# A change to a kernel

A Trainium2 kernel in Tile. Each change is traced through the code before it is run; then its result is given, and at the end why.

## The inputs

From the reference program:

~~~python
D_MODEL = 1024
BATCH = 1
SEQ = 256
DEPTH = 2
CTX_LEN = 256
GRID_W = 64
BLOCK = 128
HEAD_DIM = 64
ROPE_THETA = 10000.0
EPS = 1e-6
ML_HEADS = 4
ML_DIM = 128
ML_WIDTH = ML_HEADS * ML_DIM
WIN_Q_HEADS = 8
WIN_KV_HEADS = 2
WINDOW = 128
WIN_WIDTH = WIN_Q_HEADS * HEAD_DIM
WIN_KV_WIDTH = WIN_KV_HEADS * HEAD_DIM
GLB_Q_HEADS = 8
GLB_KV_HEADS = 2
GLB_WIDTH = GLB_Q_HEADS * HEAD_DIM
GLB_KV_WIDTH = GLB_KV_HEADS * HEAD_DIM
N_BRANCH = 3
BRANCH_WIDTH = 512
D_FF = ((8 * D_MODEL + 3 * 256 - 1) // (3 * 256)) * 256
SPLITS = (ML_WIDTH, ML_WIDTH, ML_WIDTH, ML_WIDTH, 2 * ML_HEADS, 2 * ML_HEADS,
          WIN_WIDTH, WIN_KV_WIDTH, WIN_KV_WIDTH,
          GLB_WIDTH, GLB_KV_WIDTH, GLB_KV_WIDTH,
          N_BRANCH * D_MODEL)
D_IN = sum(SPLITS)
ML_F_OFF = 4 * ML_WIDTH + 2 * ML_HEADS
kernel_name = 'hybrid_mlstm_swa_axial_gqa_dit'
_drawn_inputs = setup_inputs
def setup_inputs(seed: int = 0) -> dict:
    key = jax.random.key(seed)
    ks = jax.random.split(key, 24)
    f32 = jnp.float32
    def lin(k, shape, fan_in):
        return jax.random.normal(k, shape, f32) * fan_in ** -0.5
    def gain(k, shape):
        return 1.0 + 0.05 * jax.random.normal(k, shape, f32)
    b_in = 0.02 * jax.random.normal(ks[8], (DEPTH, D_IN), f32)
    f_bias = 3.0 + 3.0 * jax.random.uniform(ks[9], (DEPTH, 2 * ML_HEADS), f32)
    b_in = b_in.at[:, ML_F_OFF:ML_F_OFF + 2 * ML_HEADS].set(f_bias)
    return {
        'x': jax.random.normal(ks[0], (BATCH, SEQ, D_MODEL), f32),
        'c': jax.random.normal(ks[1], (BATCH, D_MODEL), f32),
        'ctx': jax.random.normal(ks[2], (BATCH, CTX_LEN, D_MODEL), f32),
        'c_ctx': jax.random.normal(ks[3], (D_MODEL,), f32),
        'w_mod': lin(ks[4], (DEPTH, D_MODEL, 6 * D_MODEL), D_MODEL),
        'b_mod': 0.02 * jax.random.normal(ks[5], (DEPTH, 6 * D_MODEL), f32),
        'norm1_g': gain(ks[6], (DEPTH, D_MODEL)),
        'w_in': lin(ks[7], (DEPTH, D_MODEL, D_IN), D_MODEL),
        'b_in': b_in,
        'ml_norm_g': gain(ks[10], (DEPTH, ML_HEADS, ML_DIM)),
        'win_sink': jax.random.normal(ks[11], (DEPTH, WIN_Q_HEADS), f32),
        'qn_g': gain(ks[12], (DEPTH, HEAD_DIM)),
        'kn_g': gain(ks[13], (DEPTH, HEAD_DIM)),
        'w_br': lin(ks[14], (DEPTH, N_BRANCH, BRANCH_WIDTH, D_MODEL), BRANCH_WIDTH),
        'w_o': lin(ks[15], (DEPTH, D_MODEL, D_MODEL), D_MODEL),
        'norm2_g': gain(ks[16], (DEPTH, D_MODEL)),
        'w_ff1': lin(ks[17], (DEPTH, D_MODEL, D_FF), D_MODEL),
        'w_ff3': lin(ks[18], (DEPTH, D_MODEL, D_FF), D_MODEL),
        'w_ff2': lin(ks[19], (DEPTH, D_FF, D_MODEL), D_FF),
        'final_g': gain(ks[20], (D_MODEL,)),
    }
def setup_inputs(seed=0):
    import zlib
    import numpy as np
    out = dict(_drawn_inputs(seed))
    spreads = {}
    factors = {'ml_norm_g': 4.197, 'win_sink': 8.0, 'qn_g': 8.0, 'kn_g': 8.0}
    for name, (base, spread) in spreads.items():
        noise = np.random.default_rng([zlib.crc32(name.encode()), seed]).standard_normal(out[name].shape)
        drawn = base * np.exp(spread * noise) if base else spread * noise
        out[name] = jnp.asarray(drawn.astype(out[name].dtype))
    for name, factor in factors.items():
        out[name] = (out[name] * factor).astype(out[name].dtype)
    return out
~~~

## The kernel

This version passes the check below. Parts that the changes do not touch are left out, as marked.

~~~python
from contextlib import ExitStack, nullcontext
import numpy as np
import concourse.bacc as bacc
import concourse.bass as bass
import concourse.tile as tile
from concourse import mybir
from concourse.bass_utils import run_bass_kernel_spmd
F32 = mybir.dt.float32
F32R = mybir.dt.float32r
AF = mybir.ActivationFunctionType
ALU = mybir.AluOpType
I32 = mybir.dt.int32
BF16 = mybir.dt.bfloat16
PSUM = bass.MemoryType.PSUM
AHEAD = 2
RS_MAGIC, RS_B, RS_C = float(0x5F1FFFF9), 2.38924456, 0.703952253
RS_K = 0.5 * RS_C
D = 1024
SEQ = 256
CTX = 256
T = SEQ + CTX
DEPTH = 2
NKB = 8
HD = 64
EPS = 1e-6
WINDOW = 128
GRID_W = 64
NH = 4
DFF = 2816
NFF = DFF // 128
THIRDS = ((0, 8), (8, 8), (16, 6))
NEG = -1.0e30
B_Q, B_K, B_V, B_O = 0, 4, 8, 12
B_WQ, B_WK, B_WV = 16, 20, 21
B_GQ, B_GK, B_GV = 22, 26, 27
B_G = 28
NW_IN = 52
B_IF = NW_IN
NB_IN = NW_IN + 1
C_ID, C_ONE, C_BD, C_MOD, C_COS, C_SIN = 0, 128, 129, 131, 133, 389
C_MA, C_MB, C_SUM, C_STRIP, C_IFS = 645, 773, 901, 965, 1028
NCST = 1156
P_BIN = 0
P_BMOD = P_BIN + 2 * NB_IN
P_N1 = P_BMOD + 2 * 48
P_N2 = P_N1 + 16
P_FG = P_N2 + 16
P_MLG = P_FG + 8
P_QN = P_MLG + 8
P_KN = P_QN + 2
P_SINK = P_KN + 2
P_C = P_SINK + 16
NSP = P_C + 16
LATE = {2: 4, 5: 4}
MOD1 = 12
LATE0 = 8
EARLY = (1, 2, 3, 4, 5, 5, 5, 5)
WARM = (30, 10, 0, 0, 0, 0, 0, 0, 0)
FFN_MODS, OUT_MODS = 2, 6
URGENT = 50
MSB = ((2, 3), (0, 1))
class Blank:
    def __getattr__(self, _):
        return self
    def __call__(self, *args, **kwargs):
        return self
    def __getitem__(self, _):
        return self
class Net:
    def __init__(self, nc, tc, es, io, out, plan=None):
        self.nc, self.tc, self.io, self.out = nc, tc, io, out
        self.n = 0
        self.plan, self.used, self.sent, self.ready, self.ahead = plan, [], 0, {}, 0
        pool = lambda name, bufs, **kw: es.enter_context(tc.tile_pool(name=name, bufs=bufs, **kw))
        self.cp = pool("cp", 1)
        self.pools = {
            "wraw": pool("wraw", 5), "wlo": pool("wlo", 8), "whi": pool("whi", 8),
            "hx": pool("hx", 16), "m": pool("m", 9), "y": pool("y", 16), "wk": pool("wk", 5), "pt": pool("pt", 4),
            "q": pool("q", 19), "n": pool("n", 3), "g": pool("g", 2), "h": pool("h", 6),
            "sm": pool("sm", 12), "sn": pool("sn", 6), "sc": pool("sc", 8),
        }
        for name, bufs in (("mm", 3), ("s", 2), ("tr", 2), ("acc", 1)):
            self.pools[name] = pool(name, bufs, space=PSUM)
        self.cst = self.cp.tile([128, NCST], F32, name="cst")
        self.sp = self.cp.tile([128, NSP], F32, name="sp")
        self.X = self.cp.tile([128, NKB, T], F32, name="X")
        self.hb = self.cp.tile([128, 2, NW_IN - B_O], F32, name="hb")
        self.b1 = self.cp.tile([128, 8], F32, name="b1")
        self.gk = self.cp.tile([128, 52], F32, name="gk")
        self.gqb = self.cp.tile([128, 8], F32, name="gqb")
        self.hmg = self.cp.tile([128, 8], F32, name="hmg")
        self.nsk = self.cp.tile([128, 16], F32, name="nsk")
        self.sel = self.cp.tile([128, 64], F32R, name="sel")
        self.sel2 = self.cp.tile([128, 8], F32R, name="sel2")
        self.dup = self.cp.tile([128, 48], F32, name="dup")
        self.low = self.cp.tile([128, 1], F32, name="low")
        self.ident = self.cst[:, C_ID:C_ID + 128]
        self.ones = self.cst[:, C_ONE:C_ONE + 1]
        self.bd = self.cst[:, C_BD:C_BD + 2]
        self.cos = self.cst[:, C_COS:C_COS + 256]
        self.sin = self.cst[:, C_SIN:C_SIN + 256]
    def t(self, tag, shape, dt=F32):
        self.n += 1
        return self.pools[tag].tile(shape, dt, tag=tag, name=f"{tag}{self.n}")
    def big(self, tag, dt=F32):
        return self.t(tag, [128, 512], dt)
    def mm(self, out, a, b, start, stop):
        self.nc.tensor.matmul(out, a, b, start=start, stop=stop)
    def mm3(self, out, ah, al, bh, bl, start, stop):
        self.mm(out, ah, bh, start, False)
        self.mm(out, ah, bl, False, False)
        self.mm(out, al, bh, False, stop)
    def split_weights(self, hi, lo, raw, src):
        self.nc.sync.dma_start(raw, src)
        self.split(hi, lo, raw)
    def weights(self, name, idx, kb=8, width=128):
        key = (name, idx, kb, width)
        self.used.append(key)
        if self.plan is None:
            return [(self.nc, self.nc)] * (kb * 128 // width)
        while self.sent < min(len(self.plan), len(self.used) + self.ahead):
            k = self.plan[self.sent]
            self.ready[k] = self.fetch(*k)
            self.sent += 1
        return self.ready.pop(key)
    def fetch(self, name, idx, kb, width):
        n = kb * 128
        w = []
        for c in range(0, n, 512):
            m = min(512, n - c)
            raw, hi, lo = self.big("wraw"), self.big("whi", F32R), self.big("wlo", F32R)
            self.split_weights(hi[:, :m], lo[:, :m], raw[:, :m], self.io[name][idx][:, c:c + m])
            w += [(hi[:, k:k + width], lo[:, k:k + width]) for k in range(0, m, width)]
        return w
    def weights_halves(self, name, idx, tag):
        w = []
        for c in range(2):
            raw = self.big("pt")
            hi = self.big(tag, F32R)
            lo = self.big(tag, F32R)
            self.split_weights(hi, lo, raw, self.io[name][idx][:, 512 * c:512 * c + 512])
            w += [(hi[:, 128 * k:128 * k + 128], lo[:, 128 * k:128 * k + 128]) for k in range(4)]
        return w
    def gemm(self, ps, w, xs, c0, c1, koff=0):
        for k, (xh, xl) in enumerate(xs):
            hi, lo = w[koff + k]
            self.mm3(ps[:, :c1 - c0], hi, lo, xh[:, c0:c1], xl[:, c0:c1], k == 0, k == len(xs) - 1)
    def gemms(self, pss, ws, xs, c0, c1):
        for k, (xh, xl) in enumerate(xs):
            for ps, w in zip(pss, ws):
                self.mm3(ps[:, :c1 - c0], w[k][0], w[k][1], xh[:, c0:c1], xl[:, c0:c1], k == 0, k == len(xs) - 1)
    def split(self, hi, lo, x):
        nc = self.nc
        nc.scalar.activation(out=hi, in_=x, func=AF.Copy)
        return nc.vector.tensor_tensor(out=lo, in0=x, in1=hi.bitcast(F32), op=ALU.subtract)
    def rms_columns(self, parts, n, inv, cols, nc_):
        nc = self.nc
        nt = n // 128
        w = nt * nc_
        pa = self.big("tr")
        for b in range(nt):
            for i, p in enumerate(parts):
                self.mm(pa[:, b * nc_:b * nc_ + nc_], p[:, 128 * b:128 * b + 128], cols, i == 0, i == len(parts) - 1)
        return self.rsqrt(pa[:, :w], inv, *[self.t("sn", [128, 8])[:, :w] for _ in range(3)])
    def rsqrt(self, x, inv, ms, y, t):
        nc = self.nc
        nc.vector.tensor_scalar(out=ms, in0=x, scalar1=inv, scalar2=EPS, op0=ALU.mult, op1=ALU.add)
        nc.vector.tensor_scalar(out=y.bitcast(I32), in0=ms.bitcast(I32), scalar1=-0.5, scalar2=RS_MAGIC,
                                op0=ALU.mult, op1=ALU.add)
        nc.vector.tensor_tensor(out=t, in0=ms, in1=y, op=ALU.mult)
        nc.vector.tensor_tensor(out=t, in0=t, in1=y, op=ALU.mult)
        nc.vector.scalar_tensor_tensor(out=y, in0=t, scalar=-RS_B, in1=y, op0=ALU.add, op1=ALU.mult)
        nc.vector.scalar_tensor_tensor(out=t, in0=ms, scalar=RS_C * RS_C, in1=y, op0=ALU.mult, op1=ALU.mult)
        nc.vector.tensor_tensor(out=t, in0=t, in1=y, op=ALU.mult)
        nc.vector.scalar_tensor_tensor(out=y, in0=t, scalar=-3.0, in1=y, op0=ALU.add, op1=ALU.mult)
        return y
    def inv_rms(self, parts, n, inv, cols, nc_, tag):
        nt = n // 128
        y = self.rms_columns(parts, n, inv, cols, nc_)
        pr = self.big(tag)
        for b in range(nt):
            for g in range(nc_):
                m = 128 // nc_
                self.mm(pr[g * m:g * m + m, 128 * b:128 * b + 128],
                        y[:, b * nc_ + g:b * nc_ + g + 1].to_broadcast([128, m]), self.ident, True, True)
        return pr[:, :n]
    def setup(self):
# ... lines 188 to 209 left out
        self.m1 = self.cp.tile([128, 80, 2], F32, name="m1")
        self.m2 = self.cp.tile([128, 48, 2], F32, name="m2")
        late = [self.m1[:, 8 * i:8 * i + 8, :] for i in range(10)]
        self.mod = [[self.cp.tile([128, 8, 2], F32, name=f"mod{i}") for i in range(2)] + late[:4], late[4:]]
    def mod_rows(self, g):
# ... lines 215 to 224 left out
        mr = self.t("h", [128, 256])
        nc.scalar.activation(out=mr, in_=pm[:, :256], func=AF.Copy)
        self.pending.append((g, mr, self.sel_out[:, 4 * g:4 * g + 4]))
    def mod_finish(self, keep=0):
        while len(self.pending) > keep:
            self.mod_columns(*self.pending.pop(0))
    def mod_dve_start(self):
        self.cb = [[self.big("q") for _ in range(2)] for _ in range(2)]
        for v in range(2):
            for c in range(2):
                t = self.cb[v][c]
                self.nc.sync.dma_start(t, self.io["cc"][v:v + 1, 512 * c:512 * c + 512].to_broadcast([128, 512]))
                self.nc.scalar.activation(out=t, in_=t, func=AF.Silu)
    def mod_dve(self, blk):
        nc = self.nc
        for c in range(2):
            raw = self.big("q")
            nc.sync.dma_start(raw, self.io["w_mod1"][blk][:, 512 * c:512 * c + 512])
            junk = self.t("h", [128, 512], BF16)
            sums = (self.m1[:, blk], self.m2[:, blk if blk < 32 else blk - 32])
            for v in range(2):
                nc.vector.scalar_tensor_tensor(out=junk if v == 0 else raw, in0=raw, scalar=1.0, in1=self.cb[v][c],
                                               op0=ALU.mult, op1=ALU.mult, accum_out=sums[c][:, v:v + 1])
# ... lines 248 to 263 left out
    def urgent(self, k):
        return nullcontext() if self.plan is None else self.tc.high_priority(k)
    def after(self, ins):
        return nullcontext() if self.plan is None else self.tc.issue_after(getattr(ins, "ins", ins))
    def mod_upto(self, end):
        for blk in range(self.mods, end):
            self.mod_dve(blk)
            if blk + 1 in (24, 32, 80):
                self.mod_dve_end({24: 0, 32: 24, 80: 32}[blk + 1], blk + 1)
        self.mods = max(self.mods, end)
    def mod_columns(self, g, mr, pt):
        nc = self.nc
        for c in range(2):
            self.mm(pt[:, 2 * c:2 * c + 2], mr[:, 128 * c:128 * c + 128], self.cst[:, C_MOD:C_MOD + 2], True, True)
        nc.vector.tensor_scalar(out=self.mod[0][0][:, g, :], in0=pt[:, 0:2],
                                scalar1=self.sp[:, P_BMOD + g:P_BMOD + g + 1], scalar2=None, op0=ALU.add)
        nc.vector.tensor_scalar(out=self.mod[0][1][:, g, :], in0=pt[:, 2:4], scalar1=self.b1[:, g:g + 1],
                                scalar2=self.gk[:, g:g + 1], op0=ALU.add, op1=ALU.mult)
    def sumsq(self, parts, j, c0, c1, on_dve=False):
        nc = self.nc
        n = c1 - c0
# ... lines 285 to 292 left out
        else:
            parts.append(sq)
    def stream_rstd(self, parts, n, tag="acc"):
        return self.inv_rms(parts, n, 1.0 / D, self.ones, 1, tag)
    def new_hx(self):
        return [(self.big("hx", F32R), self.big("hx", F32R)) for _ in range(NKB)]
    def make_hx(self, hx, l, sh, sc, j, c0, c1, r, roff):
        nc = self.nc
        u = self.t("h", [128, 256])[:, :c1 - c0] if c1 - c0 <= SEQ else self.big("wk")
        nc.vector.tensor_tensor(out=u, in0=self.X[:, j, c0:c1], in1=r[:, c0 - roff:c1 - roff], op=ALU.mult)
        self.modulate(hx, l, sh, sc, j, c0, c1, u)
        return u
    def modulate(self, hx, l, sh, sc, j, c0, c1, u):
        for v, (a, b) in enumerate(((0, SEQ), (SEQ, T))):
            a, b = max(a, c0), min(b, c1)
            if a < b:
                self.nc.scalar.activation(out=u[:, a - c0:b - c0], in_=u[:, a - c0:b - c0], func=AF.Identity,
                                               scale=self.mod[l][sc][:, j, v:v + 1], bias=self.mod[l][sh][:, j, v:v + 1])
        self.split(hx[j][0][:, c0:c1], hx[j][1][:, c0:c1], u)
    def bias(self, l, blk):
        c = P_BIN + l * NB_IN + blk
        return self.sp[:, c:c + 1]
    def hbias(self, l, blk):
        return self.hb[:, l, blk - B_O:blk - B_O + 1]
    def proj(self, l, blk, hx, c0, c1, w=None, tag="mm"):
        w = w or self.weights("w_in", l * NW_IN + blk)
        ps = self.big(tag)
        self.gemm(ps, w, hx, c0, c1)
        return ps[:, :c1 - c0]
    def proj_f(self, l, blk, hx, n, tag, func=AF.Identity, w=None, ps=None):
        if ps is None:
            ps = self.proj(l, blk, hx, 0, n)
        o = self.big(tag)
        if func == AF.Tanh:
            self.nc.scalar.activation(out=o[:, :n], in_=ps[:, :n], func=func, scale=0.5, bias=self.hbias(l, blk))
        else:
            self.nc.scalar.activation(out=o[:, :n], in_=ps[:, :n], func=func, bias=self.bias(l, blk))
        return o
    def proj_v(self, l, hx):
# ... lines 332 to 341 left out
        for ps in pss:
            v.append(self.big("y"))
            self.nc.vector.tensor_tensor(out=v[-1], in0=ps, in1=bias, op=ALU.add)
        return v
    def proj_values(self, l, hx):
# ... lines 347 to 358 left out
        for ps in pss:
            v.append(self.big("q"))
            self.nc.vector.tensor_tensor(out=v[-1].rearrange("p (c k) -> p c k", c=2),
                                         in0=ps.rearrange("p (c k) -> p c k", c=2),
                                         in1=bias.rearrange("p (c k) -> p c k", c=1).to_broadcast([128, 2, 256]),
                                         op=ALU.add)
        return v
    def rope(self, f):
        nc = self.nc
        rot = self.t("h", [128, 256])
        nc.vector.stream_shuffle(out=rot, in_=f, mask=[(k + 16) % 32 for k in range(32)])
        nc.gpsimd.tensor_tensor(out=f, in0=f, in1=self.cos, op=ALU.mult)
        nc.vector.tensor_tensor(out=rot, in0=rot, in1=self.sin, op=ALU.mult)
        nc.vector.tensor_tensor(out=f, in0=f, in1=rot, op=ALU.add)
    def proj_qk(self, l, blk, hx, n, gain, keys=False):
        return self.finish_qk(*self.start_qk(l, blk, hx, n, gain, keys))
    def start_qk(self, l, blk, hx, n, gain, keys=False):
        nc = self.nc
        ps = self.proj(l, blk, hx, 0, n)
        f = self.big("n")
        sq = None
        if gain is None or keys:
            nc.scalar.activation(out=f[:, :n], in_=ps, func=AF.Identity, bias=self.bias(l, blk))
        else:
            c = 4 * l + blk - B_GQ
            nc.scalar.activation(out=f[:, :n], in_=ps, func=AF.Identity, scale=gain, bias=self.gqb[:, c:c + 1])
        if gain is not None:
            sq = self.big("n")
            nc.scalar.activation(out=sq[:, :n], in_=ps, func=AF.Square, bias=self.bias(l, blk))
        return f, sq, n, gain, keys
    def finish_qk(self, f, sq, n, gain, keys):
        nc = self.nc
        hi = self.big("q", F32R)
        lo = self.big("q", F32R)
        scales = None
        if gain is not None and keys:
            r = self.inv_rms([sq[:, :n]], n, 1.0 / HD, self.bd, 2, "tr")
            nc.vector.scalar_tensor_tensor(out=f[:, :n], in0=f[:, :n], scalar=gain, in1=r, op0=ALU.mult, op1=ALU.mult)
        elif gain is not None:
            y = self.rms_columns([sq[:, :n]], n, 1.0 / HD, self.bd, 2)
            scales = []
            for x in (-0.125, 0.125):
                scales.append(self.t("sc", [128, 8]))
                nc.vector.tensor_scalar(out=scales[-1][:, :n // 64], in0=y, scalar1=x, scalar2=None, op0=ALU.mult)
        self.rope(f[:, :SEQ])
        f, a, b = f[:, :n], hi[:, :n], lo[:, :n]
        if not keys:
            for g, x in enumerate((a, b)):
                own, other = slice(64 * g, 64 * g + 64), slice(64 - 64 * g, 128 - 64 * g)
                nc.scalar.activation(out=x[own], in_=f[own], func=AF.Copy)
                nc.vector.tensor_tensor(out=x[other], in0=f[own], in1=x[own].bitcast(F32), op=ALU.subtract)
            return hi, lo, scales
        k2 = self.big("q", F32R)
        c = k2[:, :n]
        for g, x in enumerate((a, b)):
            own = slice(64 * g, 64 * g + 64)
            for to in (0, 64):
                nc.scalar.activation(out=x[to:to + 64], in_=f[own], func=AF.Copy)
            nc.vector.tensor_tensor(out=c[own], in0=f[own], in1=x[own].bitcast(F32), op=ALU.subtract)
        return hi, lo, k2
    def gate_weights(self, l):
        w = self.t("h", [128, 256])
        self.nc.sync.dma_start(w, self.io["w_if"][l])
        return w
    def gate_part(self, ps, w, k, x):
        r = 32 * (k % 4)
        self.mm(ps[r:r + 32], w[:, 32 * k:32 * k + 32], x, k < 4, k >= 4)
    def gate_sum(self, ps):
        sb = self.big("pt")
        self.nc.scalar.activation(out=sb, in_=ps, func=AF.Copy)
        out = self.big("tr")
        self.mm(out, self.cst[:, C_IFS:C_IFS + 128], sb, True, True)
        return out
    def gate_rows(self, l, ps):
        nc = self.nc
        g = self.bias(l, B_IF)
        ig, fg, e = [self.big("pt")[:64] for _ in range(3)]
        nc.scalar.activation(out=ig, in_=ps[:64], func=AF.Identity, bias=g[:64])
        nc.vector.tensor_scalar(out=fg, in0=ps[64:128], scalar1=g[64:128], scalar2=None, op0=ALU.add)
        nc.vector.scalar_tensor_tensor(out=e, in0=fg, scalar=-1.0, in1=fg, op0=ALU.mult, op1=ALU.max)
        nc.scalar.activation(out=e, in_=e, func=AF.Exp, scale=-1.0)
        nc.scalar.activation(out=e, in_=e, func=AF.Ln, bias=1.0)
        nc.vector.scalar_tensor_tensor(out=fg, in0=fg, scalar=0.0, in1=e, op0=ALU.min, op1=ALU.subtract)
        bc = self.big("pt")[:64]
        one = self.ones.to_broadcast([128, T])
        def scan(out, a, b, op0, op1, first):
            fa, ra = slice(SEQ, T), slice(0, SEQ)
            for lo, rev in ((0, False), (32, True)):
                p = slice(lo, lo + 32)
                if not rev:
                    nc.vector.tensor_tensor_scan(out=out[p, fa], data0=a[p, fa], data1=b[p, fa], initial=first,
                                                 op0=op0, op1=op1)
                    nc.vector.tensor_tensor_scan(out=out[p, ra], data0=a[p, ra], data1=b[p, ra],
                                                 initial=out[p, T - 1:T], op0=op0, op1=op1)
                else:
                    nc.vector.tensor_tensor_scan(out=out[p, T - 1:SEQ - 1:-1], data0=a[p, T - 1:SEQ - 1:-1],
                                                 data1=b[p, T - 1:SEQ - 1:-1], initial=first, op0=op0, op1=op1)
                    nc.vector.tensor_tensor_scan(out=out[p, SEQ - 1::-1], data0=a[p, SEQ - 1::-1],
                                                 data1=b[p, SEQ - 1::-1], initial=out[p, SEQ:SEQ + 1],
                                                 op0=op0, op1=op1)
        scan(bc, fg, one, ALU.add, ALU.min, 0.0)
        mx = self.big("pt")[:64]
        nc.vector.tensor_tensor(out=ig, in0=ig, in1=bc, op=ALU.subtract)
        scan(mx, ig, ig, ALU.max, ALU.max, 0.0)
        nc.vector.tensor_tensor(out=bc, in0=bc, in1=mx, op=ALU.add)
        nc.scalar.activation(out=bc, in_=bc, func=AF.Exp, scale=-1.0)
        return ig, mx, bc
    def gate_finish(self, ig, mx, bc):
        nc = self.nc
        pt = self.big("tr")
        for b in range(4):
            nc.tensor.transpose(pt[:, 64 * b:64 * b + 64], ig[:, 128 * b:128 * b + 128], self.ident[:64, :64])
        ut = self.t("h", [128, 256])
        nc.vector.tensor_copy(ut, pt[:, :256])
        return ut, self.stack_rows(mx, T), bc
    def stack_rows(self, rows, n):
        o = self.big("pt", F32R)
        self.nc.scalar.activation(out=o[:64, :n], in_=rows[:, :n], func=AF.Copy)
        self.nc.vector.tensor_tensor(out=o[64:, :n], in0=rows[:, :n], in1=o[:64, :n].bitcast(F32), op=ALU.subtract)
        return o
    def rep(self, rows, d, h, n, tag="tr"):
        ps = self.big(tag)
        self.mm(ps[:, :n], self.sel[:, 32 * d + h:32 * d + h + 1].to_broadcast([128, 128]), rows[:, :n], True, True)
        return ps
    def mlstm_weights(self, h, n, rows):
        nc = self.nc
        ut, mx, _ = rows
# ... lines 486 to 509 left out
    def mlstm_scores(self, n, half, q, k, wt):
        for sb in MSB[half]:
            s = self.big("s")
            top = n if sb >= 2 else SEQ
            self.mm(s[:, :top], k[:, 128 * sb:128 * sb + 128], q[:, :top], True, True)
            for d in range(2):
                w, lo, hi = wt[d, sb]
                self.nc.vector.scalar_tensor_tensor(out=w[:, lo:hi], in0=s[:, lo:hi], scalar=128.0 ** -0.5,
                                                    in1=w[:, lo:hi], op0=ALU.mult, op1=ALU.mult)
    def mlstm_values(self, h, n, half, v, wt, num, den):
        parts = []
        for d in range(2):
            for i, sb in enumerate(MSB[half][::1 - 2 * d]):
# ... lines 523 to 526 left out
                for a, b in pieces:
                    self.mm(num[d][:, a:b], v[sb][:, 128 * h:128 * h + 128], w[:, a:b], i + half == 0, i + half == 2)
                    parts.append((d, sb, w, a, b))
        for d, sb, w, a, b in parts:
            r, c = 4 * d + h, 32 * (2 * (sb % 2) + d)
            self.mm(den[c:c + 32, a:b], self.cst[:, C_STRIP + 31 - r:C_STRIP + 63 - r], w[:, a:b],
                    False, h == NH - 1 and half == 1)
    def mlstm_heads(self, n, q, k, v, rows, den, other):
        nums, prev = [], None
        for h in range(NH + 1):
            for half in range(2):
                if h < NH:
                    if half == 0:
                        wt = self.mlstm_weights(h, n, rows)
                    self.mlstm_scores(n, half, q[h], k[h], wt)
                if prev is not None:
                    g, ghalf, gwt = prev
                    if ghalf == 0:
                        num = [self.big("acc"), self.big("tr")]
                    self.mlstm_values(g, n, ghalf, v, gwt, num, den)
                    if ghalf == 1:
                        nums.append([self.big("y") for _ in range(2)])
                        for d in range(2):
                            self.nc.scalar.activation(out=nums[g][d][:, :n], in_=num[d][:, :n], func=AF.Copy)
                        other(g)
                prev = (h, half, wt) if h < NH else None
        return nums
    def mlstm_den(self, n, den, rows):
        nc = self.nc
        ds = self.big("pt")
        nc.scalar.activation(out=ds[:, :n], in_=den[:, :n], func=AF.Copy)
        ps = self.big("tr")
        self.mm(ps[:64, :n], self.cst[:, C_SUM:C_SUM + 64], ds[:, :n], True, True)
        r = self.big("pt")[:64]
        nc.vector.scalar_tensor_tensor(out=r[:, :n], in0=ps[:64, :n], scalar=-1.0, in1=rows[2][:, :n],
                                       op0=ALU.mult, op1=ALU.max)
        nc.vector.tensor_tensor(out=r[:, :n], in0=ps[:64, :n], in1=r[:, :n], op=ALU.max)
        nc.vector.reciprocal(out=r[:, :n], in_=r[:, :n])
        return self.stack_rows(r, n)
    def mlstm_sum(self, h, n, nums, r, sums):
        nc = self.nc
        a, b = [x[:, :n] for x in nums]
        for d, x in ((0, a), (1, b)):
            ps = self.rep(r, d, h, n)
            nc.vector.tensor_tensor(out=x, in0=x, in1=ps[:, :n], op=ALU.mult)
        nc.vector.tensor_tensor(out=a, in0=a, in1=b, op=ALU.add)
        nc.scalar.activation(out=b, in_=a, func=AF.Square)
        for t in range(n // SEQ):
            c = 32 * (2 * t + h // 2)
            self.mm(sums[c:c + 32, :SEQ], self.dup[:, 15 - h % 2:47 - h % 2], b[:, SEQ * t:SEQ * t + SEQ],
                    h % 2 == 0, h % 2 == 1)
    def mlstm_rstd(self, n, sums):
        nc = self.nc
        m = 64 * (n // SEQ)
        ms, y, t = [self.t("h", [128, 256])[:m] for _ in range(3)]
        self.rsqrt(sums[:m, :SEQ], 1.0 / 128, ms, y, t)
        o = self.t("h", [128, 256], F32R)[:m]
        nc.vector.tensor_copy(o, y)
        nc.vector.scalar_tensor_tensor(out=o, in0=o.bitcast(F32), scalar=self.low[:m], in1=y, op0=ALU.mult, op1=ALU.add)
        return o
    def mlstm_out(self, l, h, n, num, rs, to):
        nc = self.nc
        a = num[:, :n]
        nc.vector.scalar_tensor_tensor(out=a, in0=to[:, :n], scalar=1.0, in1=a, op0=ALU.add, op1=ALU.mult)
        ps = self.big("tr")
        m = 64 * (n // SEQ)
        for t in range(n // SEQ):
            c = 2 * (2 * t + h // 2) + h % 2
            self.mm(ps[:, SEQ * t:SEQ * t + SEQ], self.sel2[:m, c:c + 1].to_broadcast([m, 128]), rs, True, True)
        nc.vector.scalar_tensor_tensor(out=a, in0=a, scalar=self.hmg[:, 4 * l + h:4 * l + h + 1], in1=ps[:, :n],
                                       op0=ALU.mult, op1=ALU.mult)
        hi = self.big("y", F32R)
        lo = self.big("y", F32R)
        self.split(hi[:, :n], lo[:, :n], a)
        return hi, lo
    def scores(self, l, pair, q, k, ctx, window, qb):
        nc = self.nc
        k0 = SEQ if ctx else 0
        nk = T - k0
        qs = slice(k0 + 128 * qb, k0 + 128 * qb + 128)
        ps = []
        for g in range(2):
            ks = slice(64 * g, 64 * g + 64)
            head = 4 * g + pair
            s = self.big("s")
            self.mm(s[:, :nk], q[g][:, qs], k[g][:, k0:T], True, False)
            self.mm(s[:, :nk], q[g][ks, qs], k[2][ks, k0:T], False, True)
            if window and not ctx:
                a, m = (128, C_MA) if qb == 0 else (0, C_MB)
                nc.vector.tensor_tensor(out=s[:, a:a + 128], in0=s[:, a:a + 128], in1=self.cst[:, m:m + 128],
                                        op=ALU.add)
            p = self.big("wk")
            nm = self.t("sm", [128, 1])
            ls = self.t("sm", [128, 1])
            sk = self.nsk[:, 8 * l + head:8 * l + head + 1] if window else 3.0e38
            neg, pos = -0.125, 0.125
            if q[2] is not None:
                c = 2 * (k0 // 128 + qb) + g
                neg, pos = [x[:, c:c + 1] for x in q[2]]
            nc.vector.tensor_scalar(out=p[:, :nk], in0=s[:, :nk], scalar1=neg, scalar2=sk, op0=ALU.mult,
                                    op1=ALU.min, accum_out=nm)
            nc.scalar.activation(out=p[:, :nk], in_=s[:, :nk], func=AF.Exp, scale=pos, bias=nm, accum_out=ls)
            if window:
                se = self.t("sm", [128, 1])
                nc.scalar.activation(out=se, in_=self.sp[:, P_SINK + 8 * l + head:P_SINK + 8 * l + head + 1],
                                     func=AF.Exp, bias=nm)
                nc.vector.tensor_tensor(out=ls, in0=ls, in1=se, op=ALU.add)
            nc.vector.reciprocal(out=ls, in_=ls)
            nc.vector.tensor_scalar(out=p[:, :nk], in0=p[:, :nk], scalar1=ls, scalar2=None, op0=ALU.mult)
            ps.append(p)
        return ps
    def transposed(self, ps, ctx):
        nk = SEQ if ctx else T
        nb = nk // 128
        pts = []
        for p in ps:
            pt = self.big("tr")
            for b in range(nb):
                self.nc.tensor.transpose(pt[:, 128 * b:128 * b + 128], p[:, 128 * b:128 * b + 128], self.ident)
            pts.append(self.big("pt"))
            self.nc.scalar.activation(out=pts[-1][:, :nk], in_=pt[:, :nk], func=AF.Copy)
        return pts
    def values(self, pts, v, window, ctx, qb, acc):
        k0 = SEQ if ctx else 0
        nb = (T - k0) // 128
        for b in range(nb):
            vb = k0 // 128 + b
            c = 256 * (vb % 2) + (0 if window else 128)
            for g in range(2):
                self.mm(acc[64 * g:64 * g + 64, 128 * qb:128 * qb + 128],
                        v[vb // 2][:, c + 64 * g:c + 64 * g + 64],
                        pts[g][:, 128 * b:128 * b + 128], b == 0, b == nb - 1)
    def attention(self, l, heads, n, ys, fill):
        nc = self.nc
        units = [(i, ctx, qb) for i in range(len(heads)) for ctx in ((False, True) if n == T else (False,))
                 for qb in range(2)]
        acc = None
        prev = None
        done = 0
        for u in range(len(units) + 1):
            cur = None
            if u < len(units):
                i, ctx, qb = units[u]
                pair, q, k, v, window = heads[i]()
                with self.urgent(URGENT):
                    cur = (self.scores(l, pair, q, k, ctx, window, qb), (v, window), ctx, qb, i)
            if prev is not None:
                pts = self.transposed(prev[0], prev[2])
            while done < len(fill) and done * len(units) < len(fill) * (u + 1):
                fill[done]()
                done += 1
            if prev is not None:
                _, v, ctx, qb, i = prev
                if qb == 0:
                    acc = self.big("acc")
                self.values(pts, *v, ctx, qb, acc)
                if qb == 1:
                    if ctx is False:
                        ys[i] = (self.big("y", F32R), self.big("y", F32R))
                    hi, lo = ys[i]
                    c = slice(SEQ, T) if ctx else slice(0, SEQ)
                    nc.scalar.activation(out=hi[:, c], in_=acc[:, :SEQ], func=AF.Copy)
                    nc.vector.tensor_tensor(out=lo[:, c], in0=acc[:, :SEQ], in1=hi[:, c].bitcast(F32), op=ALU.subtract)
            prev = cur
    def gate(self, l, i, j, hx, n):
        g = self.big("g")
        ps = self.proj(l, B_G + 8 * i + j, hx, 0, n)
        self.nc.scalar.activation(out=g[:, :n], in_=ps, func=AF.Tanh, scale=0.5, bias=self.hbias(l, B_G + 8 * i + j))
        return g
    def merge(self, l, i, j, g, ys, n, macc, wbr):
        nc = self.nc
        z = self.big("mm")
        self.gemm(z, wbr, ys, 0, n, koff=4 * (j % 2))
        m = macc[:, :n]
        if i == 0:
            nc.vector.scalar_tensor_tensor(out=m, in0=g[:, :n], scalar=1.0, in1=z[:, :n], op0=ALU.add, op1=ALU.mult)
        else:
            nc.vector.scalar_tensor_tensor(out=g[:, :n], in0=g[:, :n], scalar=1.0, in1=z[:, :n], op0=ALU.add,
                                           op1=ALU.mult)
            nc.vector.tensor_tensor(out=m, in0=m, in1=g[:, :n], op=ALU.add)
    def residual(self, l, which, j, ps, c0, c1):
        nc = self.nc
        for v, (a, b) in enumerate(((0, SEQ), (SEQ, T))):
            a, b = max(a, c0), min(b, c1)
            if a < b:
                nc.vector.scalar_tensor_tensor(out=self.X[:, j, a:b], in0=ps[:, a - c0:b - c0],
                                               scalar=self.mod[l][which][:, j, v:v + 1], in1=self.X[:, j, a:b],
                                               op0=ALU.mult, op1=ALU.add)
    def out_proj(self, l, name, idx, xs, n, which, norm, block=None):
        parts = [[], []]
        late = []
        spans = ((0, SEQ), (SEQ, T)) if n == T else ((0, SEQ),)
        pair = n < T and which == 5
        if pair:
            w2 = [self.weights(name, idx + j, len(xs)) for j in range(2)]
            ps2 = [self.big("mm") for _ in range(2)]
            self.gemms(ps2, w2, xs, 0, n)
        for j in range(8):
            w = None if pair and j < 2 else self.weights(name, idx + j, len(xs))
            if j < (LATE[which] if norm else LATE0) or n < T:
                if w is None:
                    ps = ps2[j]
                else:
                    ps = self.big("mm")
                    self.gemm(ps, w, xs, 0, n)
                self.residual(l, which, j, ps, 0, n)
                if l == 0 and which == 5 and not norm and j < OUT_MODS:
                    self.mod_upto(min(80, self.mods + 1))
                if norm:
# ... lines 736 to 739 left out
            else:
                late.append((j, w))
        for s, (a, b) in enumerate(spans):
            for j, w in late:
# ... lines 744 to 750 left out
    def scaled_hx(self, hx, l, j):
        nc = self.nc
        x, sc, sh = self.X[:, j, :SEQ], self.mod[l][4][:, j, 0:1], self.mod[l][3][:, j, :]
        hi, lo = hx[j]
        nc.scalar.activation(out=hi[:, :SEQ], in_=x, func=AF.Copy, scale=sc)
        nc.vector.scalar_tensor_tensor(out=lo[:, :SEQ], in0=x, scalar=sc, in1=hi[:, :SEQ].bitcast(F32), op0=ALU.mult,
                                       op1=ALU.subtract)
        self.split(hi[:, SEQ:SEQ + 2], lo[:, SEQ:SEQ + 2], sh)
    def ffn_gate_scaled(self, p1, p3, hi, lo, rs):
        nc = self.nc
        s, b = self.big("wk"), self.t("sc", [128, 8])
        for i, ps in enumerate((p1, p3)):
            nc.vector.tensor_tensor(out=s[:, SEQ * i:SEQ * i + SEQ], in0=ps[:, :SEQ], in1=rs, op=ALU.mult)
            nc.scalar.activation(out=b[:, i:i + 1], in_=ps[:, SEQ:SEQ + 1], func=AF.Copy)
        u, w = s[:, :SEQ], s[:, SEQ:]
        nc.scalar.activation(out=u, in_=u, func=AF.Silu, bias=b[:, 0:1])
        nc.vector.scalar_tensor_tensor(out=u, in0=w, scalar=b[:, 1:2], in1=u, op0=ALU.add, op1=ALU.mult)
        return self.split(hi[:, :SEQ], lo[:, :SEQ], u)
    def ffn_gate(self, p1, p3, hi, lo, a, b):
        nc = self.nc
        s = self.big("wk")[:, :b - a]
        nc.scalar.activation(out=s, in_=p1[:, :b - a], func=AF.Silu)
        nc.vector.tensor_tensor(out=s, in0=s, in1=p3[:, :b - a], op=ALU.mult)
        return self.split(hi[:, a:b], lo[:, a:b], s)
    def ffn(self, l, hx, n, norm, rs):
        nc = self.nc
        for third, (m0, nm) in enumerate(THIRDS):
            gs = []
            for m in range(m0, m0 + nm):
# ... lines 780 to 788 left out
                for a, b in (((0, SEQ), (SEQ, n)) if m == 0 and n == T else ((0, n if n == T else SEQ + 2),)):
                    pss = [self.big(tags[i]) for i in range(len(ws))]
                    first = 3 if m == 0 else 0
                    self.gemms(pss[:first], ws[:first], hx, a, b)
                    for ps, w in zip(pss[first:], ws[first:]):
                        self.gemm(ps, w, hx, a, b)
                    for i, (hi, lo) in enumerate(outs):
# ... lines 796 to 804 left out
    def layer(self, l, hx, n, first, gates):
# ... lines 806 to 811 left out
        else:
# ... lines 813 to 815 left out
            q = [self.proj_f(l, B_Q + h, hx, n, "m", ps=pss[h]) for h in range(3)]
            q.append(self.proj_f(l, B_Q + 3, hx, n, "m"))
            to = [self.proj_f(l, B_O + h, hx, n, "y", AF.Tanh) for h in range(NH)]
            rows = self.gate_rows(l, self.gate_sum(gates))
            k = []
        late = lambda i: self.mod_upto(-(-MOD1 * i // 11)) if first is not None else None
        for h in range(len(k), NH):
            k.append(self.proj_f(l, B_K + h, hx, T, "m"))
            late(h)
        v = self.proj_v(l, hx)
        for h in range(NH):
            late(4 + h)
        if first is not None:
            to = []
            for h in range(NH):
                to.append(self.proj_f(l, B_O + h, hx, n, "y", AF.Tanh))
                late(8 + h)
        rows = self.gate_finish(*rows)
        den = self.big("mm")
        self.mm(den[:, :n], self.cst[:, C_STRIP:C_STRIP + 1].to_broadcast([128, 128]), self.cst[:, :n], True, False)
        wq = []
        def other(h):
            if h >= 2:
                wq.append(self.proj_qk(l, B_WQ + h - 2, hx, n, None))
        nums = self.mlstm_heads(n, q, k, v, rows, den, other)
        r = self.mlstm_den(n, den, rows)
        sums = self.big("acc")
        for h in range(NH):
            self.mlstm_sum(h, n, nums[h], r, sums)
            if h < 2:
                wq.append(self.proj_qk(l, B_WQ + h + 2, hx, n, None))
            elif h == 2:
                wk = self.proj_qk(l, B_WK, hx, T, None, True)
        rs = self.mlstm_rstd(n, sums)
        wv = self.proj_values(l, hx)
        ya = [self.mlstm_out(l, h, n, nums[h][0], rs, to[h]) for h in range(NH)]
        macc = [None] * 8
        yb, yc, gq = [None] * 4, [None] * 4, [None] * 4
        st = {}
        def merge_items(i, j, ys):
            def first():
                st[j] = self.gate(l, i, j, hx, n)
            def second():
                if j % 2 == 0:
                    st["w"] = self.weights("w_br", (l * 3 + i) * 4 + j // 2)
                if i == 0:
                    macc[j] = self.big("m")
                self.merge(l, i, j, st[j], ys, n, macc[j], st["w"])
            return [first, second]
        def take_gk():
            st["gk"] = self.proj_qk(l, B_GK, hx, T, self.gk[:, 50 + l:51 + l], True)
        def take_gq(p):
            def first():
                st["q"] = self.start_qk(l, B_GQ + p, hx, n, self.gk[:, 48 + l:49 + l])
            def second():
                gq[p] = self.finish_qk(*st["q"])
            return first, second
        fill = []
        for p in range(4):
            gq1, gq2 = take_gq(p)
            fill += merge_items(0, 2 * p, ya)
            if p == 0:
                fill.append(take_gk)
            fill.append(gq1)
            a, b = merge_items(0, 2 * p + 1, ya)
            fill += [a, gq2, b]
        heads = [lambda p=p: (p, wq[p], wk, wv, True) for p in range(4)]
        self.attention(l, heads, n, yb, fill)
        fill = [f for j in range(8) for f in merge_items(1, j, yb)]
        heads = [lambda p=p: (p, gq[p], st["gk"], wv, False) for p in range(4)]
        self.attention(l, heads, n, yc, fill)
        mg = []
        for j in range(8):
# ... lines 889 to 891 left out
            if l == 0:
                if j == 0:
                    self.mod_dve_start()
                self.mod_upto(MOD1 + -(-(24 - MOD1) * (j + 1) // 8))
            mg.append((self.big("y", F32R), self.big("m", F32R)))
            self.split(mg[j][0][:, :n], mg[j][1][:, :n], macc[j][:, :n])
        hx2 = self.new_hx()
        rs2 = []
        def norm2(s, parts):
            a, b = ((0, SEQ), (SEQ, T))[s]
            rs = self.stream_rstd(parts, b - a)
            if n < T:
                rs2.append(self.big("pt")[:, :SEQ])
                nc.scalar.activation(out=rs2[0], in_=rs, func=AF.Copy)
                return
            for j in range(8):
                self.make_hx(hx2, l, 3, 4, j, a, b, rs, a)
# ... lines 909 to 928 left out
    def run(self):
# ... lines 930 to 932 left out
        for j in range(4):
            nc.sync.dma_start(self.X[:, 2 * j:2 * j + 2, :], self.io["x4"][j])
        self.sel_out = self.big("acc")
        zero = self.t("pt", [128, 512], BF16)
        nc.vector.memset(zero, 0.0)
        warm = self.big("mm")
        def keep_warm(n):
            for i in range(n):
                self.mm(warm, zero[:, :128], zero, True, True)
        keep_warm(WARM[0])
        self.mod_rows(0)
# ... lines 944 to 951 left out
        for g in range(8):
            for m in range(len(ws), min(5, EARLY[g])):
                if m < 4:
                    ws.append(self.weights("w_in", blocks[m]))
                else:
                    ws.append(self.weights_halves("w_in", blocks[m], "q"))
            keep_warm(WARM[g + 1])
            us.append(self.big("m"))
            nc.vector.tensor_tensor(out=us[g], in0=self.X[:, g, :], in1=rs, op=ALU.mult)
            self.modulate(hx, 0, 0, 1, g, 0, T, us[g])
# ... lines 962 to 977 left out
        nc.vector.tensor_reduce(out=self.low, in_=ident[:, :, 16:32], axis=mybir.AxisListType.XY, op=ALU.add,
                                negate=True)
        nc.vector.memset(self.dup, 0.0)
        for c in (15, 31):
# ... lines 982 to 985 left out
def blocks_of(w):
    k, m = w.shape
    return w.reshape(k // 128, 128, m // 128, 128).transpose(2, 1, 0, 3).reshape(m // 128, 128, k)
def pair_perm():
    idx = []
    for p in range(4):
        idx += list(range(64 * p, 64 * p + 64)) + list(range(64 * (p + 4), 64 * (p + 4) + 64))
    return np.array(idx)
def shape_constants():
# ... lines 995 to 1023 left out
    return c
def pack(x, c, ctx, c_ctx, w_mod, b_mod, norm1_g, w_in, b_in, ml_norm_g, win_sink, qn_g, kn_g,
         w_br, w_o, norm2_g, w_ff1, w_ff3, w_ff2, final_g):
    f = np.float32
    o = {}
    xt = np.concatenate([x[0], ctx[0]], 0).T.reshape(4, 2, 128, T)
    o["x4"] = np.ascontiguousarray(xt.transpose(0, 2, 1, 3))
    o["cst"] = shape_constants()
# ... lines 1032 to 1037 left out
        def put(b0, w, b):
            win[l, b0:b0 + w.shape[1] // 128] = blocks_of(w)
            bins[l, b0:b0 + w.shape[1] // 128] = b.reshape(-1, 128)
# ... lines 1041 to 1062 left out
    for l in range(DEPTH):
        for i in range(3):
            w = w_br[l, i] if i == 0 else w_br[l, i][perm]
            wbr.append(blocks_of(w).reshape(4, 2, 128, 512).transpose(0, 2, 1, 3).reshape(4, 128, 1024))
    o["w_br"] = np.concatenate(wbr)
    o["w_o"] = np.concatenate([blocks_of(w_o[l]) for l in range(DEPTH)])
# ... lines 1069 to 1095 left out
def build(arrays):
    nc = bacc.Bacc("TRN2", target_bir_lowering=False, num_devices=1, dynamic_dma_scratch_size=1024)
    io = {k: nc.dram_tensor(k, a.shape, F32, kind="ExternalInput").ap() for k, a in arrays.items()}
    out = nc.dram_tensor("out", (D, SEQ), F32, kind="ExternalOutput").ap()
    dry = Net(Blank(), Blank(), Blank(), Blank(), Blank())
    dry.run()
    with tile.TileContext(nc) as tc:
        with ExitStack() as es:
            Net(nc, tc, es, io, out, dry.used).run()
    return nc
def kernel(**inputs):
    arrays = pack(**{k: np.asarray(v) for k, v in inputs.items()})
    nc = build(arrays)
    r = run_bass_kernel_spmd(nc, [arrays], core_ids=[0])
    return np.ascontiguousarray(r.results[0]["out"].T).reshape(1, SEQ, D)
~~~

## The check

Each version is built for the chip and then run in the instruction-level simulator with its race detector on. The run must end, and the outputs must be finite and agree with the reference within bounds. A version can fail by a data race, a semaphore race, a deadlock, NaN or inf, wrong values, a read of memory that it has not written, or a refusal by the build. The simulator fills memory that was never written with NaN and refuses most reads of bytes that still belong to an earlier tile. Tile gives a tile its slot at its first write; tiles of one tag take their slots in the order in which the code first writes them, while other ready work may be reordered; a deadlock over slots is found when the kernel is built. The race detector takes semaphore waits and drains, with what follows from them, as order. Queue order serves between TensorE's matmuls and transposes, except in the row-tile case below; on another engine it does not order a compute instruction's write after an earlier compute instruction's read, whatever the distance. It also counts as data races, when nothing orders them, two engines on one PSUM bank and 32-partition quadrant, reads included; two matmuls from different row tiles of one tiling mode into one bank and quadrant; and two Pool instructions in which different Q7 cores both read or both write the same 16 partitions, the cores being counted from each operand's start partition. A wait on an engine's compute instruction covers its earlier compute instructions. Most reads of SBUF or PSUM bytes last written under another tensor's name are refused, padding included.

## Change 1, to the kernel above

~~~diff
--- before.py
+++ after.py
@@ -76,7 +76,7 @@
         self.pools = {
             "wraw": pool("wraw", 5), "wlo": pool("wlo", 8), "whi": pool("whi", 8),
             "hx": pool("hx", 16), "m": pool("m", 9), "y": pool("y", 16), "wk": pool("wk", 5), "pt": pool("pt", 4),
-            "q": pool("q", 19), "n": pool("n", 3), "g": pool("g", 2), "h": pool("h", 6),
+            "q": pool("q", 13), "pv": pool("pv", 2), "n": pool("n", 3), "g": pool("g", 2), "h": pool("h", 6),
             "sm": pool("sm", 12), "sn": pool("sn", 6), "sc": pool("sc", 8),
         }
         for name, bufs in (("mm", 3), ("s", 2), ("tr", 2), ("acc", 1)):
@@ -408,14 +408,14 @@
                 nc.scalar.activation(out=x[own], in_=f[own], func=AF.Copy)
                 nc.vector.tensor_tensor(out=x[other], in0=f[own], in1=x[own].bitcast(F32), op=ALU.subtract)
             return hi, lo, scales
-        k2 = self.big("q", F32R)
-        c = k2[:, :n]
+        lows = [self.big("q", F32R) for _ in range(2)]
         for g, x in enumerate((a, b)):
             own = slice(64 * g, 64 * g + 64)
             for to in (0, 64):
                 nc.scalar.activation(out=x[to:to + 64], in_=f[own], func=AF.Copy)
-            nc.vector.tensor_tensor(out=c[own], in0=f[own], in1=x[own].bitcast(F32), op=ALU.subtract)
-        return hi, lo, k2
+                nc.vector.tensor_tensor(out=lows[g][to:to + 64, :n], in0=f[own], in1=x[own].bitcast(F32),
+                                        op=ALU.subtract)
+        return hi, lo, *lows
     def gate_weights(self, l):
         w = self.t("h", [128, 256])
         self.nc.sync.dma_start(w, self.io["w_if"][l])
@@ -606,11 +606,10 @@
         qs = slice(k0 + 128 * qb, k0 + 128 * qb + 128)
         ps = []
         for g in range(2):
-            ks = slice(64 * g, 64 * g + 64)
             head = 4 * g + pair
             s = self.big("s")
             self.mm(s[:, :nk], q[g][:, qs], k[g][:, k0:T], True, False)
-            self.mm(s[:, :nk], q[g][ks, qs], k[2][ks, k0:T], False, True)
+            self.mm(s[:, :nk], q[g][:, qs], k[2 + g][:, k0:T], False, True)
             if window and not ctx:
                 a, m = (128, C_MA) if qb == 0 else (0, C_MB)
                 nc.vector.tensor_tensor(out=s[:, a:a + 128], in0=s[:, a:a + 128], in1=self.cst[:, m:m + 128],
@@ -635,32 +634,28 @@
             nc.vector.tensor_scalar(out=p[:, :nk], in0=p[:, :nk], scalar1=ls, scalar2=None, op0=ALU.mult)
             ps.append(p)
         return ps
-    def transposed(self, ps, ctx):
-        nk = SEQ if ctx else T
-        nb = nk // 128
-        pts = []
-        for p in ps:
+    def transposed(self, ps, ctx, qb, pts):
+        nb = (SEQ if ctx else T) // 128
+        for p, to in zip(ps, pts):
             pt = self.big("tr")
             for b in range(nb):
                 self.nc.tensor.transpose(pt[:, 128 * b:128 * b + 128], p[:, 128 * b:128 * b + 128], self.ident)
-            pts.append(self.big("pt"))
-            self.nc.scalar.activation(out=pts[-1][:, :nk], in_=pt[:, :nk], func=AF.Copy)
-        return pts
-    def values(self, pts, v, window, ctx, qb, acc):
+            self.nc.scalar.activation(
+                out=to.rearrange("p (b q) -> p b q", q=SEQ)[:, :nb, 128 * qb:128 * qb + 128],
+                in_=pt[:, :128 * nb].rearrange("p (b q) -> p b q", q=128), func=AF.Copy)
+    def values(self, pts, v, window, ctx, acc):
         k0 = SEQ if ctx else 0
         nb = (T - k0) // 128
         for b in range(nb):
             vb = k0 // 128 + b
             c = 256 * (vb % 2) + (0 if window else 128)
             for g in range(2):
-                self.mm(acc[64 * g:64 * g + 64, 128 * qb:128 * qb + 128],
-                        v[vb // 2][:, c + 64 * g:c + 64 * g + 64],
-                        pts[g][:, 128 * b:128 * b + 128], b == 0, b == nb - 1)
+                self.mm(acc[64 * g:64 * g + 64, :SEQ], v[vb // 2][:, c + 64 * g:c + 64 * g + 64],
+                        pts[g][:, SEQ * b:SEQ * b + SEQ], b == 0, b == nb - 1)
     def attention(self, l, heads, n, ys, fill):
         nc = self.nc
         units = [(i, ctx, qb) for i in range(len(heads)) for ctx in ((False, True) if n == T else (False,))
                  for qb in range(2)]
-        acc = None
         prev = None
         done = 0
         for u in range(len(units) + 1):
@@ -671,16 +666,17 @@
                 with self.urgent(URGENT):
                     cur = (self.scores(l, pair, q, k, ctx, window, qb), (v, window), ctx, qb, i)
             if prev is not None:
-                pts = self.transposed(prev[0], prev[2])
+                if prev[3] == 0:
+                    pts = [self.t("pv", [128, 4 * SEQ]) for _ in range(2)]
+                self.transposed(prev[0], prev[2], prev[3], pts)
             while done < len(fill) and done * len(units) < len(fill) * (u + 1):
                 fill[done]()
                 done += 1
             if prev is not None:
                 _, v, ctx, qb, i = prev
-                if qb == 0:
+                if qb == 1:
                     acc = self.big("acc")
-                self.values(pts, *v, ctx, qb, acc)
-                if qb == 1:
+                    self.values(pts, *v, ctx, acc)
                     if ctx is False:
                         ys[i] = (self.big("y", F32R), self.big("y", F32R))
                     hi, lo = ys[i]
~~~

### Trace

1. The hunks, in order.
 - Pools: tag `q` goes from 19 to 13 slots; new SBUF tag `pv` has 2 slots.
 - `finish_qk`, keys: `k2` becomes two tiles `lows`, each filled on both partition halves. The return is now hi, lo and two lows.
 - `scores`: the second matmul contracts all 128 partitions, using `k[2 + g]`.
 - `transposed`: ACT copies from a `tr` bank into a `pv` tile [128, 1024], strided by `qb`; tag `pt` is no longer used there.
 - `values`: one 256-column matmul per block and group, into `acc`.
 - `attention`: `pv` tiles are made at qb 0; values and `acc` move to qb 1.

2. Space. `q` loses 6 × 2048 = 12288 bytes per partition and `pv` adds 2 × 4096 = 8192. The total falls by 4096 bytes, so the pools fit.

3. Is the low product right? For g=0, `q[0]` holds high on partitions 0-63 and low on 64-127. `k[2]` is now the low of key group 0 on both halves. The second matmul adds q_hi·k_lo + q_lo·k_lo, and the first gives (q_hi + q_lo)·k_hi. The sum is the full product with one extra tiny correct term. For g=1 the halves swap, and both halves are again filled. `lows[g][to:to + 64, :n]` is written for to = 0 and 64, and `x[own]` is written by then: for g=1 the pass to=0 copies into `x[0:64]` while the subtract reads `x[64:128]`, which is not written until to=64!

4. Test that last point. With g=1, own = 64:128. At to=0 the ACT copy fills `lo[0:64]` only. The subtract into `lows[1][0:64]` then reads `x[own]` = `lo[64:128]`, whose first write is the ACT copy at to=64, later in the code. For g=0, own = 0:64 is written at to=0, so it is sound. For g=1 the subtract at to=0 reads a half that the current tile has not received: bytes never written, or an earlier `q` tile's. In the code's order, the first key projection (`wk` of layer 0) meets this. The slot may have held `cb`, `raw` or `weights_halves` tiles, so the read meets another tile's bytes. This is a definite fault at run time, if the build is reached.

5. The `pv` copy: at qb=0, columns b·256 + 0..127 for b < nb; at qb=1, b·256 + 128..255. `values` reads `SEQ * b` to `SEQ * b + SEQ` for the same nb, so both halves are present. With ctx, nb = 2 and columns 0..511 are used. ACT reads PSUM and writes SBUF, which is legal. Each acc group writes 256 fp32 columns in one bank, with g=0 on quadrants 0-1 and g=1 on quadrants 2-3, so neither start clears the other's bits.

6. Slots of `q`, layer 0, n = T. First-write order: `wq[0]`..`wq[3]` are tiles 1-8, `wk` (hi, lo, two lows) 9-12, `wv` 13-14, `gk` 15-18, `gq[0]` 19-20. All of 1-14 are needed in window attention, against 13 slots. Does tile 14 already block for ever? It waits for `wq[0]`, whose last reader is scores of unit 3 (pair 0, ctx, qb 1). Scores do not read `wv`. Units 0 and 1 are transposed into the two `pv` tiles, freeing their `wk`-tag probability tiles; units 2 and 3 then need 4 of the 5 slots. So unit 3's scores can run, `wq[0]` goes, and tiles 14 and 15 get slots. That point resolves on the printed lines; `proj_values` is partly left out.

7. Next, `gk`. Tiles 16 and 17 take `wq[1]`'s slots after unit 7's scores. Tile 18, the last `lows[1]`, takes a slot of `wq[2]`, free only after unit 11's scores. Until tile 18 is written, the `n` tile `f` of `gk` stays held.

8. Fill timing: 25 items over 16 units. Item k runs at the first u with 16k < 25(u+1). `take_gk` (k=2) and the `start_qk` of `gq[0]` (3) fall at u=1, `finish_qk` of `gq[0]` (5) at u=3, `start_qk` of `gq[1]` (9) at u=5, and its `finish_qk` (11) at u=7.

9. Tag `n` has 3 slots. The `gk` f is held for tile 18. The `gq[0]` f is held because tiles 19 and 20 come after 18 in tag order. The `gq[1]` f takes the third slot. The `gq[1]` sq must wait for the `gk` f.

10. At u=7, `rms_columns` makes a `tr` tile `pa` whose first write reads that sq. Tiles of one tag are first written in code order, so every later `tr` tile waits behind it. At u=7 the transposes of unit 6 precede the fill; those of unit 7 (trip u=8) come after `pa`. Without them, the probability tiles of unit 7 (2), unit 8 (2) and half of unit 9 (1) fill all 5 `wk` slots. Units 10 and 11 cannot finish their scores.

11. The cycle: tile 18 waits for `wq[2]`; `wq[2]` for unit 11's scores; these for a `wk` slot; that for unit 7's transposes; these for a `tr` tile behind `pa`; `pa` for sq; sq for the `gk` f; that f for tile 18. Could reordering of ready work break it? Every link is a data need, a wait for a held slot or same-tag order, and `urgent` only changes priority.

12. The old count as a check: tiles before `gk` numbered 13 and `gk` took 3, giving 16. `gq[0]` made 18 of 19, so neither f was held for a late score. The removed slots are what create the hold.

13. Ranking. The unwritten read of step 4 is certain in a run but needs a built kernel. The slot cycle of step 11 is found while building, hence earlier. The forecast is a deadlock over `q`, `n`, `tr` and `wk` slots in layer 0's window attention. What remains uncertain is the left-out code, which could only use more of those tags.

Verdict before the run: it deadlocks (chance of passing: 2 in 100).

### Result

The version deadlocked.

~~~text
DeadlockException: Deadlock detected!
Tile n638_2709 (needed by I-2710, InstActivation from kernel.py::387) is waiting for a slot of tag 'n' of pool 'n' (bufs=3); all of that tag's slots are held by n518_2259, n537_2343, n637_2707.
Tile q529_2297 (needed by I-2303, InstTensorTensor from kernel.py::416) is waiting for a slot of tag 'q' of pool 'q' (bufs=13); all of that tag's slots are held by q405_1761, q406_1762, q418_1821, q419_1822, q431_1881, q432_1882, q434_1888, q435_1889, q457_2046, q458_2048, q520_2263, q521_2264, q528_2296.
Tile wk722_3010 (needed by I-3013, InstTensorScalarPtr from kernel.py::625) is waiting for a slot of tag 'wk' of pool 'wk' (bufs=5); all of that tag's slots are held by wk663_2804, wk668_2817, wk688_2887, wk693_2901, wk717_2996.
Tile s744_3088 (needed by I-3089, InstMatmult from kernel.py::108) is waiting for a slot of tag 's' of pool 's' (bufs=2); all of that tag's slots are held by s721_3006, s739_3075.
Tile mm858_3490 (needed by I-3491, InstMatmult from kernel.py::108) is waiting for a slot of tag 'mm' of pool 'mm' (bufs=3); all of that tag's slots are held by mm636_2682, mm736_3046, mm836_3410.
Tile whi903_3654 (needed by I-3657, InstActivation from kernel.py::154) is waiting for a slot of tag 'whi' of pool 'whi' (bufs=8); all of that tag's slots are held by whi756_3121, whi808_3323, whi811_3329, whi831_3399, whi834_3405, whi853_3479, whi856_3485, whi900_3648.
Tile wraw970_3904 (needed by I-3907, InstDMACopy from kernel.py::114) is waiting for a slot of tag 'wraw' of pool 'wraw' (bufs=5); all of that tag's slots are held by wraw902_3653, wraw918_3719, wraw921_3725, wraw936_3779, wraw939_3785.
If the tiles on a line above must be live at the same time, raise bufs= for their tag or give some of them another tag.
  line 1104, in kernel: nc = build(arrays)
  line 1098, in build: with tile.TileContext(nc) as tc:
~~~

## Trying a fix

Step 11 found it: q529, the last low of `gk`, waits on 13 `q` slots, n518 is its f, n638 the sq that `pa` reads, and wk722 the late probability tile. Step 4's read of `x[64:128]` before its first write is a second fault, mended here too.

~~~diff
--- before.py
+++ after.py
@@ -77,5 +77,5 @@
             "wraw": pool("wraw", 5), "wlo": pool("wlo", 8), "whi": pool("whi", 8),
             "hx": pool("hx", 16), "m": pool("m", 9), "y": pool("y", 16), "wk": pool("wk", 5), "pt": pool("pt", 4),
-            "q": pool("q", 13), "pv": pool("pv", 2), "n": pool("n", 3), "g": pool("g", 2), "h": pool("h", 6),
+            "q": pool("q", 15), "pv": pool("pv", 2), "n": pool("n", 3), "g": pool("g", 2), "h": pool("h", 6),
             "sm": pool("sm", 12), "sn": pool("sn", 6), "sc": pool("sc", 8),
         }
@@ -412,5 +412,5 @@
         for g, x in enumerate((a, b)):
             own = slice(64 * g, 64 * g + 64)
-            for to in (0, 64):
+            for to in (64 * g, 64 - 64 * g):
                 nc.scalar.activation(out=x[to:to + 64], in_=f[own], func=AF.Copy)
                 nc.vector.tensor_tensor(out=lows[g][to:to + 64, :n], in0=f[own], in1=x[own].bitcast(F32),
~~~

With 15 slots, tile 18 follows unit 7's scores, before `pa` of `gq[1]`. The later sq tiles wait for units 11 and 15, whose scores still fit 5 `wk` slots; layer 1 also closes. Global attention keeps 14 `q` tiles. Space is 15 × 2048 + 8192 = 38912 bytes, the original total. Own half first removes the unwritten read. The margin is thin, and left-out users of `q` or `tr` remain the risk. Chance of passing: 82 in 100.

The patched version passed the check.

The patched version passed, but was not run on a chip. It cures the fault: 15 slots let the last `gk` low be written after unit 7's scores, and its f then leaves an `n` slot to the sq that `pa` reads. It gives up two of the six cut slots, and with them the change's 4096-byte saving. Both hunks ran together, so the pass does not prove alone the new order, `(64 * g, 64 - 64 * g)`, which removes the early read; the code does support it.

## Why change 1 failed

The deciding rule is that Tile assigns a slot at a tile's first write, and that tiles of one tag are first written in code order, so one late tile holds back all behind it. Before the change, 19 slots and three tiles per key projection left room for `gk` and `gq[0]` without waiting for a late score.

On a chip. The build stops while the instructions are being ordered, so no program exists and nothing reaches a chip.

The trace in hindsight. The forecast was right, and by the right cause. Steps 7 to 11 decided it.

Step 12's "The removed slots are what create the hold" is incomplete. The fourth key tile is needed as well: with three tiles per key projection `gk` ends at tile 16, which 13 slots serve from `wq[1]`. Step 3's "`x[own]` is written by then" is false for g=1, as its own next clause and step 4 say.

Step 13's claim that left-out code "could only use more of those tags" is a guess.

The second fault, step 4's early read of `lo[64:128]`, stands in the failing code, but no run showed it, since the build stopped first. The patched version lacks it: it writes the own half before the other half.

To carry over. When a change cuts a tag's slots or adds tiles to it, number the tiles in first-write order and find which reader frees each late slot. Then check whether that reader needs something, through the order within another tag such as `tr`, that waits on the late tile.
